# A change to a kernel

A Trainium2 kernel in raw Bass. Each change is traced through the code before it is run; then its result is given, and at the end why.

## The inputs

From the reference program:

~~~python
D_MODEL = 1024
BATCH = 1
SEQ = 256
DEPTH = 2
DEC_BATCH = 8
DEC_SEQ = 4
PAST_LEN = 2048
PAGE_SIZE = 128
HEAD_DIM = 64
MIX_WIDTH = D_MODEL
A_GROUPS = ((128, 1), (512, 4), (2048, 16))
A_HEADS_PER_GROUP = 2
A_HEADS = A_HEADS_PER_GROUP * len(A_GROUPS)
A_WIDTH = A_HEADS * HEAD_DIM
B_WIDTH = (MIX_WIDTH - A_WIDTH) // 2
C_WIDTH = MIX_WIDTH - A_WIDTH - B_WIDTH
C_HEADS = C_WIDTH // HEAD_DIM
CONV_WIDTH = 3
CHUNK = 128
BAND_BLOCK = 128
N_BUCKETS = 32
REL_MAX_DIST = 2048
PEER_HEADS = 8
N_KEYS = 128
N_EXPERTS = N_KEYS * N_KEYS
D_KEY = 256
TOPK_HALF = 16
TOPK = 16
PEER_BLOCK = 256
EPS = 1e-6
NEG = -1e30
SCALE = HEAD_DIM ** -0.5
IN_COLS = 3 * A_WIDTH + 3 * B_WIDTH + 2 * C_WIDTH
IN_SPLITS = (A_WIDTH, 2 * A_WIDTH, 3 * A_WIDTH, 3 * A_WIDTH + B_WIDTH, 3 * A_WIDTH + 2 * B_WIDTH,
             3 * A_WIDTH + 3 * B_WIDTH, 3 * A_WIDTH + 3 * B_WIDTH + C_WIDTH)
kernel_name = 'hymba_dilated_conv_gmlp_peer_step'
_drawn_inputs = setup_inputs
def setup_inputs(seed: int = 0) -> dict:
    key = jax.random.key(seed)
    ks = jax.random.split(key, 24)
    f32 = jnp.float32
    def nrm(k, shape, scale):
        return jax.random.normal(k, shape, f32) * scale
    return {
        'x_prompt': nrm(ks[0], (BATCH, SEQ, D_MODEL), 1.0),
        'x_sample': nrm(ks[1], (DEC_BATCH, DEC_SEQ, D_MODEL), 1.0),
        'cache_a_kv_w128': nrm(ks[2], (DEPTH, DEC_BATCH, min(A_GROUPS[0][0], PAST_LEN), 2, A_HEADS_PER_GROUP, HEAD_DIM), 1.0),
        'cache_a_kv_w512': nrm(ks[3], (DEPTH, DEC_BATCH, min(A_GROUPS[1][0], PAST_LEN), 2, A_HEADS_PER_GROUP, HEAD_DIM), 1.0),
        'cache_a_kv_w2048': nrm(ks[4], (DEPTH, DEC_BATCH, min(A_GROUPS[2][0], PAST_LEN), 2, A_HEADS_PER_GROUP, HEAD_DIM), 1.0),
        'state_b_conv': nrm(ks[5], (DEPTH, DEC_BATCH, CONV_WIDTH - 1, B_WIDTH), 1.0),
        'rel_bias': nrm(ks[6], (N_BUCKETS, A_HEADS), 0.5),
        'norm_mix': 1.0 + nrm(ks[7], (DEPTH, D_MODEL), 0.05),
        'w_in': nrm(ks[8], (DEPTH, D_MODEL, IN_COLS), D_MODEL ** -0.5),
        'q_norm': 1.0 + nrm(ks[9], (DEPTH, HEAD_DIM), 0.05),
        'k_norm': 1.0 + nrm(ks[10], (DEPTH, HEAD_DIM), 0.05),
        'conv_w': nrm(ks[11], (DEPTH, CONV_WIDTH, B_WIDTH), CONV_WIDTH ** -0.5),
        'c_v_norm': 1.0 + nrm(ks[12], (DEPTH, C_HEADS, HEAD_DIM), 0.05),
        'c_ws': nrm(ks[13], (DEPTH, C_HEADS, CHUNK, CHUNK), CHUNK ** -0.5),
        'c_bs': 1.0 + nrm(ks[14], (DEPTH, C_HEADS, CHUNK), 0.1),
        'w_out': nrm(ks[15], (DEPTH, MIX_WIDTH, D_MODEL), MIX_WIDTH ** -0.5),
        'norm_ffn': 1.0 + nrm(ks[16], (DEPTH, D_MODEL), 0.05),
        'peer_wq': nrm(ks[17], (DEPTH, D_MODEL, PEER_HEADS * D_KEY), D_MODEL ** -0.5),
        'peer_k1': nrm(ks[18], (DEPTH, N_KEYS, D_KEY // 2), (D_KEY // 2) ** -0.5),
        'peer_k2': nrm(ks[19], (DEPTH, N_KEYS, D_KEY // 2), (D_KEY // 2) ** -0.5),
        'peer_u': nrm(ks[20], (DEPTH, N_EXPERTS, D_MODEL), D_MODEL ** -0.5),
        'peer_v': nrm(ks[21], (DEPTH, N_EXPERTS, D_MODEL), 0.25),
    }
def setup_inputs(seed=0):
    import zlib
    import numpy as np
    out = dict(_drawn_inputs(seed))
    spreads = {}
    factors = {'q_norm': 5.394}
    for name, (base, spread) in spreads.items():
        noise = np.random.default_rng([zlib.crc32(name.encode()), seed]).standard_normal(out[name].shape)
        drawn = base * np.exp(spread * noise) if base else spread * noise
        out[name] = __import__('jax').numpy.asarray(drawn.astype(out[name].dtype))
    for name, factor in factors.items():
        out[name] = (out[name] * factor).astype(out[name].dtype)
    return out
~~~

## The kernel

This version passes the check below. Parts that the changes do not touch are left out, as marked.

~~~python
from contextlib import ExitStack
import numpy as np
import concourse.bass as bass
from concourse import mybir
F32 = mybir.dt.float32
U32 = mybir.dt.uint32
ACT = mybir.ActivationFunctionType
ALU = mybir.AluOpType
AX = mybir.AxisListType
P = 128
D = 1024
DEPTH = 2
SEQ = 256
NB, NT = 8, 4
NS = NB * NT
TOKENS = SEQ + NS
TILES = 3
ROWS = (P, P, NS)
T0 = (0, P, 2 * P)
HD = 64
GROUPS = ((128, 1), (512, 4), (2048, 16))
NG = len(GROUPS)
# ... lines 23 to 28 left out
KCH = D // P
TOK_W = 352
TOK = AW + CW
W_SLOT = KCH * TOK_W
PAIR = 2 * P
OUTS = ("A0", "A1", "B0", "B1", "q0", "q1", "q2", "k0", "k1", "k2", "AS", "BS", "xb0", "gc0", "xb1", "gc1",
        "T1", "T2", "u1", "u2", "mx0", "mx1", "gb0", "gb1")
BY_DVE = ("gc0", "gc1", "T2", "mx0", "mx1")
BY_ACT = tuple(n for n in OUTS if n not in BY_DVE or n == "T2")
CHUNKS = (("A", ("A0", "A1")), ("B", ("B0", "B1")), (0, ("q0", "q1")), (1, ("q2", "k0")), (2, ("k1", "k2")),
# ... lines 39 to 45 stand in the diff
REL_MAX = 2048
NEG = -1e30
EPS = 1e-6
SCALE = HD ** -0.5
PH = 8
NK = 128
NE = NK * NK
TOP = 16
PICKS = PH * TOP
GROUP = 2
# ... lines 56 to 83 stand in the diff
            if FIRST_WRING <= j < FIRST_QF and n >= COLS - BEFORE_W:
                continue
            break
        slot.append(j)
        before.append(last[j])
        count[j] += 1
        use.append(count[j])
        last[j] = n
# ... lines 92 to 99 left out
def shape_constants():
# ... lines 101 to 139 left out
    sixteen = np.tile(np.arange(TOP, dtype=np.float32), (P, 1))
# ... lines 141 to 144 left out
def trunk(nc, io):
    ctx = ExitStack()
    with ctx:
        def sb(name, shape, dt=F32):
            return ctx.enter_context(nc.sbuf_tensor(name, shape, dt))
        def sem(name):
            return ctx.enter_context(nc.semaphore(name))
        xr = sb("xr", [P, KCH, TOKENS])
        xn = sb("xn", [P, TILES, D])
        xt = sb("xt", [P, KCH, TOKENS])
        yt = sb("yt", [P, KCH, TOKENS])
        wring = sb("wring", [P, 2, W_SLOT])
# ... lines 157 to 160 left out
        sixteen = sb("sixteen", [P, TOP])
# ... lines 162 to 164 left out
        qf = sb("qf", [P, 16, TOKENS])
        scores = sb("scores", [P, 16 * NK])
        cand = sb("cand", [P, 16 * NK])
# ... lines 168 to 173 left out
        ktt = sb("ktt", [P, DEPTH, 2, NK])
# ... lines 175 to 190 left out
        ts = sb("ts", [P, PH, TOP])
# ... lines 192 to 194 left out
        tabf = junk[:, 512:768].rearrange("p (a k) -> p a k", a=2)
        pos = junk[:, 768:1024].rearrange("p (a k) -> p a k", a=2)
        eidx = sb("eidx", [P, PICKS])
        gmax = sb("gmax", [P, PH // 2])
        gsum = sb("gsum", [P, PH // 2])
        layer0 = sb("layer0", [P, 1])
        idx = sb("idx", [P, COLS], U32)
        gate = sb("gate", [P, COLS])
# ... lines 203 to 208 left out
        flat_xn = xn[:, :, :].rearrange("p i n -> p (i n)")
        flat_diag = diag[:, :, :].rearrange("p s n -> p (s n)")
        ring = [arena[:, 2 * D * j:2 * D * (j + 1)] for j in range(8)]
        ring += [flat_yt[:, 0:2 * D], flat_w[:, 0:2 * D], flat_w[:, 2 * D:4 * D], flat_qf[:, 0:2 * D], flat_qf[:, 2 * D:4 * D]]
        at = 0
# ... lines 214 to 251 left out
        bank = [ctx.enter_context(nc.psum_tensor(f"bank{i}", [P, 512], F32)) for i in range(8)]
        lg_ps = {1: (((0, 2), bank[4][:, 0:512]), ((1, 3), bank[5][:, 0:512]), ((4,), bank[6][:, 0:256]), ((5,), bank[7][:, 0:256])),
                 0: (((0, 2, 4), bank[3][:, 0:384]), ((1, 3, 5), bank[4][:, 0:384]))}
        new_ps = [bank[b][0:NS, 0:NG * NS].rearrange("p (h n) -> p h n", h=NG) for b in (7, 3)]
        old_ps = [bank[b][0:NS, 0:3 * P].rearrange("p (h n) -> p h n", h=3) for b in (7, 3)]
        prob_banks = {1: (bank[5], bank[6], bank[7]), 0: (bank[3], bank[4])}
        ya_bank = {1: bank[6], 0: bank[5]}
        pts_ps = bank[6][:, 0:HEADS * NS].rearrange("p (h n) -> p h n", h=HEADS)
        pte_ps = bank[6][:, 256:256 + HEADS * NS].rearrange("p (h n) -> p h n", h=HEADS)
# ... lines 261 to 267 stand in the diff
        mask_loaded, mix_ready = sem("mask_loaded"), sem("mix_ready")
        rel_ready, bias_ps, bias_wide, bias_sample = sem("rel_ready"), sem("bias_ps"), sem("bias_wide"), sem("bias_sample")
        skew_written, toep_loaded = sem("skew_written"), sem("toep_loaded")
        w_loaded = [sem("w_loaded0"), sem("w_loaded1")]
        sq_done, ms_ps, root_done, xt_done = sem("sq_done"), sem("ms_ps"), sem("root_done"), sem("xt_done")
        x_done, xs_ps, xs_done = sem("x_done"), sem("xs_ps"), sem("xs_done")
        in_ps, took_a, took_d = sem("in_ps"), sem("took_a"), sem("took_d")
        cv_sq, cv_mean, cv_root, vc_done = sem("cv_sq"), sem("cv_mean"), sem("cv_root"), sem("vc_done")
        qms_ps, qk_root, qk_done = sem("qms_ps"), sem("qk_root"), sem("qk_done")
        row_ps, row_copied, q_written = sem("row_ps"), sem("row_copied"), sem("q_written")
        k_in, v_in, q_in = [sem(f"k_in{j}") for j in range(4)], [sem(f"v_in{j}") for j in range(NB)], [sem(f"q_in{j}") for j in range(2)]
        kq_done, kq_summed, new_read = sem("kq_done"), sem("kq_summed"), sem("new_read")
        logit_ps, max_done, exp_done, prob_done = sem("logit_ps"), sem("max_done"), sem("exp_done"), sem("prob_done")
        probt_ps, probt_done, ya_ps, ya_done = sem("probt_ps"), sem("probt_done"), sem("ya_ps"), sem("ya_done")
        pnew_ps, pnew_done, pv_done, yas_done, yb_done = sem("pnew_ps"), sem("pnew_done"), sem("pv_done"), sem("yas_done"), sem("yb_done")
        rows_out, shift_out, y_out, conv_kept = sem("rows_out"), sem("shift_out"), sem("y_out"), sem("conv_kept")
        h_ps, h_done, hsq_done, hms_ps, hroot_done, ht_done = (
# ... lines 285 to 290 stand in the diff
        dot_done, diag_done, v_used = sem("dot_done"), sem("diag_done"), sem("v_used")
        N_ROWS = 2 + NG * NT + 2 + 1
        ident = ident2[:, 0, :]
# ... lines 294 to 300 stand in the diff
            return bank[(2, 0, 7)[i]]
        def out_bank(name):
            return bank[OUTS.index(name) % 3]
        def by_act(l, name):
            return len(BY_ACT) * l + BY_ACT.index(name) + 1
        def by_dve(l, name):
            return len(BY_DVE) * l + BY_DVE.index(name) + 1
        block = ctx.enter_context(nc.Block())
        @block.sync
        def _(sp):
            sp.dma_start(relb[0:N_BUCKETS, :], io["rel_bias"]).then_inc(const_loaded, 16)
            sp.dma_start(cprompt, io["c_prompt"]).then_inc(const_loaded, 16)
            sp.dma_start(cturn, io["c_turn"]).then_inc(const_loaded, 16)
            sp.dma_start(csample, io["c_sample"].rearrange("p (g t n) -> p g t n", g=NG, t=NT)).then_inc(const_loaded, 16)
            sp.dma_start(cother, io["c_other"]).then_inc(const_loaded, 16)
            sp.dma_start(ident2[:, :, :], io["c_ident"].rearrange("p (a n) -> p a n", a=2)).then_inc(const_loaded, 16)
            sp.dma_start(means[:, :, :], io["c_means"].rearrange("p (a n) -> p a n", a=2)).then_inc(const_loaded, 16)
            sp.dma_start(sixteen[:, :], io["c_sixteen"]).then_inc(const_loaded, 16)
            sp.dma_start(xr[:, :, :], io["x_cols"]).then_inc(x_loaded, 16)
            sp.dma_start(gains[:, :, :], io["gain_cols"]).then_inc(small_loaded, 16)
            def load_w(l, c):
                if c < N_IN:
                    which = CHUNKS[c][0]
                    if which in ("A", "B"):
                        dst, src = wring[:, c % 2, 0:KCH * TOK_W], io["w_tok"][l, 0 if which == "A" else 1]
                    else:
                        dst, src = wring[:, c % 2, 0:KCH * PAIR], io["w_col"][l, which]
                elif c < N_IN + N_OUT:
                    dst, src = wring[:, c % 2, 0:KCH * PAIR], io["w_out"][l, c - N_IN]
# ... lines 330 to 335 stand in the diff
                sp.dma_start(gcv[:, l, :], io["c_v_norm"].rearrange("l h d -> l (h d)")[l].partition_broadcast(P)).then_inc(small_loaded, 16)
                sp.dma_start(brow[:, l, :], io["c_bs"][l]).then_inc(small_loaded, 16)
                sp.dma_start(cwt[:, l, 0:2, :], io["conv_cols"][l, 0:2 * P].rearrange("(c p) j -> p c j", p=P)).then_inc(small_loaded, 16)
                sp.dma_start(cwt[0:64, l, 2, :], io["conv_cols"][l, 2 * P:BW]).then_inc(small_loaded, 16)
                sp.dma_start(cst[:, l, 0:2, :], io["state_cols"][l, 0:2 * P].rearrange("(c p) j -> p c j", p=P)).then_inc(small_loaded, 16)
                sp.dma_start(cst[0:64, l, 2, :], io["state_cols"][l, 2 * P:BW]).then_inc(small_loaded, 16)
                sp.dma_start(ktt[:, l, :, :], io["key_cols"][l]).then_inc(small_loaded, 16)
            for l in range(DEPTH):
                if l:
                    sp.wait_ge(v_used, COLS * (l - 1) + LAST_WRING + 1)
                    load_w(l, 0)
                    load_w(l, 1)
# ... lines 348 to 359 stand in the diff
                    sp.dma_start(io["y_prompt"][0, i * P:(i + 1) * P], xn[:, i, :]).then_inc(y_out, 16)
                else:
                    sp.dma_start(io["y_sample"].rearrange("b t d -> (b t) d"), xn[0:NS, 2, :]).then_inc(y_out, 16)
            sp.wait_ge(y_out, 48)
            sp.wait_ge(shift_out, 16 * 3 * NB * DEPTH)
            sp.wait_ge(rows_out, 16 * N_ROWS * DEPTH)
        @block.gpsimd
        def _(pool):
            pool.wait_ge(bias_wide, 1)
            pool.dma_start(skew.rearrange("h p n -> p h n"), wide[:, :, :]).then_inc(skew_written, 16)
            for l in range(DEPTH):
                pool.dma_start(wmt[:, l, :, :], io["mix_cols"][l]).then_inc(mask_loaded, 16)
            pool.wait_ge(wss_clear, 1)
            for l in range(DEPTH):
                for b in range(NB):
                    r = slice(b * NT, b * NT + NT)
                    pool.dma_start(wss[r, l, :, r], io["mix_cols"][l, 0:NT, :, 0:NT]).then_inc(mask_loaded, 16)
# ... lines 377 to 379 left out
            def load_k(l, b):
                pool.dma_start(kc[:, b % 4], io["cache_rows"][l, b, 0]).then_inc(k_in[b % 4], 16)
            def load_v(l, b):
                pool.dma_start(vc[b], io["cache_rows"][l, b, 1]).then_inc(v_in[b], 16)
            def load_q(b):
                pool.dma_start(qbs[b % 2], qrows.rearrange("(b t) n -> b t n", t=NT)[b].partition_broadcast(P)).then_inc(q_in[b % 2], 16)
            for l in range(0, DEPTH):
                if l:
                    pool.wait_ge(v_used, COLS * l)
# ... lines 389 to 418 left out
                pool.dma_start(io["k_cols"][l], kt[:, :, 0:SEQ]).then_inc(rows_out, 16)
                pool.wait_ge(vc_done, 2 * (l + 1))
                pool.dma_start(io["v_rows"][l].rearrange("(i p) n -> p i n", p=P), tok[:, 0:2, 0:AW]).then_inc(rows_out, 16)
                pool.dma_start(io["chunk_v"].rearrange("l b t h d -> l (b t) (h d)")[l], tok[0:NS, 2, AW:TOK]).then_inc(rows_out, 16)
                pool.wait_ge(row_copied, 2 * l + 2)
                out_s = [io["kvs128"], io["kvs512"], io["kvs2048"]]
                for g, (win, _) in enumerate(GROUPS):
                    for t in range(NT):
                        pool.dma_start(out_s[g].rearrange("l b r k h d -> l b r k (h d)")[l, :, win - NT + t],
                                       kvn[t:NS:NT, :, g * P:g * P + P]).then_inc(rows_out, 16)
                pool.wait_ge(conv_kept, l + 1)
                pool.dma_start(io["conv_rows"][l, 0:2 * P].rearrange("(c p) j -> p c j", p=P), crt[:, 0:2, :]).then_inc(rows_out, 16)
                pool.dma_start(io["conv_rows"][l, 2 * P:BW], crt[0:64, 2, :]).then_inc(rows_out, 16)
# ... lines 432 to 443 stand in the diff
                        out=ring[j], out_offset=None, in_=io["peer_uv"],
                        in_offset=bass.IndirectOffsetOnAxis(ap=idx[:, n:n + 1], axis=0)).then_inc(row_in[j], 16)
        @block.scalar
        def _(a):
# ... lines 448 to 452 left out
            def norm_square(l, i):
                a.activation(xt[:, :, cols_of(i)], xr[:, :, cols_of(i)], ACT.Square).then_inc(sq_done, 1)
            def norm_root(l, i):
                a.wait_ge(ms_ps, 3 * l + i + 1)
                a.activation(rs[:, cols_of(i)], ms_bank(i)[:, 0:ROWS[i]], ACT.Sqrt, bias=eps[:, 0:1]).then_inc(root_done, 1)
            def y_copy(l, i):
                b0 = 4 + 2 * (i % 2)
                a.wait_ge(v_used, COLS * l + GROUP * TILE_END[i])
# ... lines 461 to 474 left out
            def tok_out(l, name):
# ... lines 476 to 479 left out
                if name[0] == "A":
                    a.activation(vals[0:r, 0:TOK_W], b[0:r, 0:TOK_W], ACT.Copy).then_inc(took_a, 1)
# ... lines 482 to 493 left out
            def qk_out(l, j):
# ... lines 495 to 498 left out
                a.activation(sqb[:, j, :], b[:, 0:TOKENS], ACT.Square).then_inc(took_a, 1)
            def qk_sqrt(l, j):
                a.wait_ge(qms_ps, 6 * l + j + 1)
                a.activation(sqb[:, j, :], bank[ms_of[j]][:, 0:TOKENS], ACT.Sqrt, bias=eps[:, 0:1]).then_inc(qk_root, 1)
            def col_out(l, name, dst, func=ACT.Copy):
                w = dst.shape[0]
                a.wait_ge(in_ps, len(OUTS) * l + OUTS.index(name) + 1)
                a.activation(dst, out_bank(name)[0:w, 0:TOKENS], func).then_inc(took_a, 1)
# ... lines 507 to 521 left out
            def ya_copy(l, slot, q):
                a.wait_ge(ya_ps, 2 * l + slot + 1)
                a.activation(yt[:, 0:3, q * P:q * P + P],
                             ya_bank[q][:, 0:384].rearrange("p (g n) -> p g n", g=NG), ACT.Copy).then_inc(ya_done, 1)
# ... lines 526 to 531 left out
            def h_square(l, j):
                a.wait_ge(h_done, 8 * l + j + 1)
                a.activation(xt[:, j, :], xr[:, j, :], ACT.Square).then_inc(hsq_done, 1)
            def xn_copy(l, i):
                b0 = (4, 6, 2)[i]
                a.wait_ge(xn_ps, 3 * l + i + 1)
# ... lines 538 to 553 stand in the diff
                for n in range(c0, c1):
                    a.activation(weight[:, n:n + 1], act[:, n:n + 1], ACT.Copy, scale=gate[:, n:n + 1])
                a.drain()
                if c1 > 16:
                    a.wait_ge(v_used, COLS * l + c1 - 16)
                for n in range(c0, c1):
# ... lines 560 to 573 stand in the diff
                        norm_square(l, i)
                    for i in range(TILES):
                        norm_root(l, i)
                    a.wait_ge(skew_written, 16)
# ... lines 578 to 599 left out
                a.activation(qrow, bank[6][0:NS, 0:AW], ACT.Copy).then_inc(row_copied, 1)
# ... lines 601 to 611 left out
                a.activation(kvn[:, 0, :], bank[6][0:NS, 0:AW], ACT.Copy).then_inc(row_copied, 1)
# ... lines 613 to 618 left out
                a.activation(gu[64:128, 0, :], out_bank("T1")[64:128, 0:TOKENS], ACT.Gelu_apprx_tanh).then_inc(took_a, 1)
# ... lines 620 to 622 left out
                a.activation(gt[0:64, 2, :], out_bank("T2")[64:128, 0:TOKENS], ACT.Copy).then_inc(took_a, 1)
# ... lines 624 to 637 left out
                a.activation(pte[0:NS, :, :], pte_ps[0:NS], ACT.Copy).then_inc(probt_done, 1)
                a.wait_ge(pnew_ps, l + 1)
                a.activation(pnew[:, :, :], pnew_sum, ACT.Copy).then_inc(pnew_done, 1)
                for j in range(KCH):
                    h_square(l, j)
                    if j == 3:
# ... lines 644 to 669 stand in the diff
                        xn_copy(l, 1)
                        xn_copy(l, 2)
                    for i in range(2):
                        if b == TILE_END[i] + 2:
# ... lines 674 to 680 left out
        def _(v):
# ... lines 682 to 689 left out
            v.tensor_tensor(relt, relb[:, :].unsqueeze(2).broadcast_to([N_BUCKETS + 1, HEADS, P]),
                            cturn.unsqueeze(1).broadcast_to([N_BUCKETS + 1, HEADS, P]), ALU.mult).then_inc(rel_ready, 1)
# ... lines 692 to 706 left out
            def cv_means(l, n, tiles):
# ... lines 708 to 712 left out
                v.tensor_scalar(h, h, 1.0 / HD, EPS, ALU.mult, ALU.add).then_inc(cv_mean, 1)
# ... lines 714 to 745 left out
            def read_logits(l, q):
                n = P * (q + 1)
                for heads, b in lg_ps[q]:
                    k = len(heads)
                    hs = slice(heads[0], heads[-1] + 1, 2)
                    v.scalar_tensor_tensor(out=lgp[:, q, hs, 0:n], in0=b.rearrange("p (h n) -> p h n", h=k),
                                           scalar=SCALE, in1=toep[:, hs, 2 * P - n:2 * P], op0=ALU.mult, op1=ALU.add)
            def softmax_max(l, slot, n, rows, logits):
# ... lines 754 to 760 left out
                v.tensor_tensor(dmax[0:rows, :].rearrange("p (g h) -> p g h", h=2),
                                nall[0:rows, :].unsqueeze(1).broadcast_to([rows, NG, 2]),
                                nmax[0:rows, :].rearrange("p (g h) -> p g h", h=2), ALU.subtract).then_inc(max_done, 1)
            def softmax_share(l, slot, n, rows, logits):
# ... lines 765 to 776 left out
                v.tensor_tensor(lg, lg, part[0:rows, :].unsqueeze(2).broadcast_to([rows, HEADS, n]), ALU.mult).then_inc(prob_done, 1)
            def conv_in(l, ch, name):
# ... lines 779 to 783 left out
                v.tensor_tensor(zs[0:w, ch, :, 2:6], b[0:w, SEQ:TOKENS].rearrange("p (b t) -> p b t", b=NB),
                                xbt[0:w, ch, SEQ:TOKENS].rearrange("p (b t) -> p b t", b=NB), ALU.mult).then_inc(took_d, 1)
# ... lines 786 to 804 left out
            def mixed(l, i):
                b = out_bank("mx0" if i == 0 else "mx1")
                at_, r, c = 3 * P if i == 2 else 0, ROWS[i], cols_of(i)
                m = b[:, at_:at_ + 3 * r].rearrange("p (c n) -> p c n", c=3)
                v.tensor_tensor(yt[64:128, 5, c], m[64:128, 0, :], gu[64:128, 0, c], ALU.mult)
                last = v.tensor_tensor(yt[:, 6:8, c], m[:, 1:3, :], gu[:, 1:3, c], ALU.mult)
                if i != 1:
# ... lines 812 to 869 stand in the diff
                v.drain()
                v.tensor_copy(tabf[:, :, ps], tab[:, :, ps])
# ... lines 872 to 883 stand in the diff
                    v.tensor_reduce(pos[:, key, ps], buf.rearrange("p (n a) -> p n a", a=TOP), AX.X, ALU.add)
                v.drain()
# ... lines 886 to 901 stand in the diff
                    j = SLOT_OF[n]
                    v.wait_ge(row_in[j], 16 * (USES[j] * l + USE[n]))
                    last = v.scalar_tensor_tensor(out=ring[j][:, 0:D], in0=ring[j][:, 0:D], scalar=1.0, in1=xn[:, i, :],
                                                  op0=ALU.mult, op1=ALU.mult, accum_out=hid[:, n:n + 1])
                last.then_inc(dot_done, 1)
            v.wait_ge(small_loaded, 16 * (1 + 7 * DEPTH))
            for l in range(0, DEPTH):
# ... lines 909 to 967 left out
                v.tensor_tensor(yt[0:64, 5, :], acc[0:64, 2, :], gt[0:64, 2, :], ALU.mult).then_inc(yb_done, 1)
# ... lines 969 to 974 left out
                for j in range(KCH):
                    v.wait_ge(h_ps, 8 * l + j + 1)
                    v.tensor_tensor(xr[:, j, :], bank[j % 3][:, 0:TOKENS], xr[:, j, :], ALU.add).then_inc(h_done, 1)
# ... lines 978 to 980 left out
                for k in range(KCH):
                    v.scalar_tensor_tensor(out=xt[:, k, :], in0=xr[:, k, :], scalar=gains[:, l, KCH + k:KCH + k + 1], in1=rs[:, :],
                                           op0=ALU.mult, op1=ALU.mult).then_inc(ht_done, 1)
                route_top(l, 0)
                route_merge(l, 0)
# ... lines 986 to 991 stand in the diff
                        v.wait_ge(xn_done, 3 * l + 3)
                    dots(l, b)
                    for p in range(1, NP):
                        if b == TOP_AFTER[p]:
                            route_top(l, p)
                        if b == MERGE_AFTER[p]:
# ... lines 998 to 1007 left out
        def _(pe):
            pe.wait_ge(rel_ready, 1)
            for h in range(HEADS):
                pe.matmul(bank[h][:, 0:PITCH], relw[:, h, :], cprompt[:, h // 2, :], start=True, stop=True).then_inc(bias_ps, 1)
# ... lines 1012 to 1102 left out
            def mix(l, i):
# ... lines 1104 to 1107 left out
                for c in range(3):
                    o = out_bank(name)[:, at_ + c * r:at_ + (c + 1) * r]
                    h0, h1 = (0, 1) if c == 0 else (2 * c - 1, 2 * c + 1)
                    b = brow[:, l, 0:P] if i < 2 else brow[:, l, 0:NT].unsqueeze(1).broadcast_to([CH, NB, NT])
                    pe.matmul(o[64 if c == 0 else 0:128, :], pick_head[:, h0:h1, :].rearrange("k h d -> k (h d)"), b, start=True, stop=False)
                    for h in range(h0, h1):
                        rows = slice(64 * ((h + 1) % 2), 64 * ((h + 1) % 2) + 64)
                        wt = wmt[:, l, h, :] if i < 2 else wss[:, l, h, :]
                        last = pe.matmul(o[rows, :], tok[0:r, i, AW + h * HD:AW + h * HD + HD], wt, start=False, stop=True)
                if i != 1:
# ... lines 1118 to 1145 stand in the diff
                for k in range(KCH):
                    o = bank[b0 + k // 4][:, k % 4 * P:(k % 4 + 1) * P]
                    if i < 2:
                        last = pe.transpose(o, xt[:, k, cols_of(i)], ident)
                    else:
# ... lines 1151 to 1159 left out
            def add_rows(l, n, i, last_one):
                b0, r = 4 + 2 * (i % 2), ROWS[i]
                pe.wait_ge(diag_done, COLS * l + n + 1)
# ... lines 1163 to 1166 left out
            for l in range(0, DEPTH):
# ... lines 1168 to 1249 left out
                for j in range(KCH):
                    c = N_IN + j // 2
                    w = wring[:, c % 2, 0:KCH * PAIR].rearrange("p (k n) -> p k n", k=KCH)
                    pe.wait_ge(w_loaded[c % 2], 16 * (N_W // 2 * l + c // 2 + 1))
                    if j >= 3:
                        pe.wait_ge(h_done, 8 * l + j - 2)
                    for k in range(KCH):
                        last = pe.matmul(bank[j % 3][:, 0:TOKENS], w[:, k, (j % 2) * P:(j % 2 + 1) * P], yt[:, k, :], start=(k == 0), stop=(k == KCH - 1))
                    last.then_inc(h_ps, 1)
                    if j >= 2:
                        pe.wait_ge(hsq_done, 8 * l + j - 1)
                        pe.matmul(bank[3][:, 0:TOKENS], means[:, 0, :], xt[:, j - 2, :], start=(j == 2), stop=False)
                for k in (KCH - 2, KCH - 1):
# ... lines 1263 to 1298 stand in the diff
                        token_rows(l, 1)
                        token_rows(l, 2)
                    if end:
                        if i == 0:
# ... lines 1303 to 1363 left out
def kernel(**inputs):
# ... lines 1365 to 1368 left out
    io = {name: nc.dram_tensor(name, a.shape, F32, kind="ExternalInput").ap() for name, a in arrays.items()}
    for name, shape in _OUTS:
        io[name] = nc.dram_tensor(name, shape, F32, kind="ExternalOutput").ap()
# ... lines 1372 to 1374 left out
~~~

## The check

Each version is built for the chip and then run in the instruction-level simulator with its race detector on. The run must end, and the outputs must be finite and agree with the reference within bounds. A version can fail by a data race, a semaphore race, a deadlock, NaN or inf, wrong values, a read of memory that it has not written, or a refusal by the build. The simulator fills memory that was never written with NaN and refuses most reads of bytes that still belong to an earlier tile. The race detector takes semaphore waits and drains, with what follows from them, as order. Queue order serves between TensorE's matmuls and transposes, except in the row-tile case below; on another engine it does not order a compute instruction's write after an earlier compute instruction's read, whatever the distance. It also counts as data races, when nothing orders them, two engines on one PSUM bank and 32-partition quadrant, reads included; two matmuls from different row tiles of one tiling mode into one bank and quadrant; and two Pool instructions in which different Q7 cores both read or both write the same 16 partitions, the cores being counted from each operand's start partition. A wait on an engine's compute instruction covers its earlier compute instructions. Most reads of SBUF or PSUM bytes last written under another tensor's name are refused, padding included.

## Change 1, to the kernel above

~~~diff
--- before.py
+++ after.py
@@ -39,7 +39,7 @@
           ("A", ("AS",)), ("B", ("BS",)), (3, ("xb0", "gc0")), (4, ("xb1", "gc1")), (5, ("T1", "T2")),
           (6, ("u1", "u2")), (7, ("gb0", "gb1")))
 N_IN, N_OUT, N_Q = len(CHUNKS), 4, 8
-N_W = N_IN + N_OUT + N_Q
+N_W = N_IN + N_OUT + 2
 CHUNK_OF = {name: c for c, (_, names) in enumerate(CHUNKS) for name in names}
 IN_DONE = [OUTS.index(names[-1]) + 1 for _, names in CHUNKS]
 N_BUCKETS = 32
@@ -56,28 +56,30 @@
 COLS = 2 * PICKS + PICKS // 4
 GROUPS_A_LAYER = COLS // GROUP
 TILE_END = (2 * PICKS // 2 // GROUP, 2 * PICKS // GROUP, COLS // GROUP)
-PART_HEADS = 2
-PART_COLS = PART_HEADS * TOP
-NP = COLS // PART_COLS
-TOP_AFTER = (None, None, 7, 19, 31, 43, 55, 71, 83)
-MERGE_AFTER = (None, 1, 10, 22, 34, 46, 58, 74, 86)
-PICK_AFTER = (None, 3, 14, 26, 38, 50, 62, 78, 90)
-GATE_AFTER = (None, 5, 17, 29, 41, 53, 65, 81, 93)
-COPY_AFTER = (None, None, None, None, 6, 18, 30, 42, 54)
+PARTS = ((0, 0, 1), (0, 1, 1), (0, 2, 2), (0, 4, 2), (0, 6, 2), (1, 0, 2), (1, 2, 2), (1, 4, 2), (1, 6, 2), (2, 0, 2))
+NP = len(PARTS)
+COL0 = (0, 16, 32, 64, 96, 128, 160, 192, 224, 256)
+PART_AT = {c: p for p, c in enumerate(COL0)}
+TOP_AFTER = (None, None, 1, 7, 19, 31, 43, 55, 71, 83)
+MERGE_AFTER = (None, None, 3, 10, 22, 34, 46, 58, 74, 86)
+PICK_AFTER = (None, None, 5, 14, 26, 38, 50, 62, 78, 90)
+GATE_AFTER = (None, 0, 6, 17, 29, 41, 53, 65, 81, 93)
+COPY_AFTER = (None, None, None, None, None, 15, 18, 30, 42, 54)
+QUERY_AT = {1: (5, 0), 3: (5, 1), 5: (6, 0), 7: (6, 1), 9: (7, 0), 11: (7, 1)}
 XN_GROUP = 58
 PITCH = 384
 LOW = -3.0e38
 SLOTS = 13
-PLAIN = 9
+SLOT_ORDER = (0, 1, 8, 9, 10, 2, 3, 4, 5, 6, 7, 11, 12)
 FIRST_WRING, FIRST_QF = 9, 11
-BEFORE_QF = 22
+BEFORE_QF = 30
 BEFORE_W = 24
 def slot_table():
     slot, before, use, count, last = [], [], [], [0] * SLOTS, [None] * SLOTS
     at = 0
     for n in range(COLS):
         while True:
-            j = at % SLOTS
+            j = SLOT_ORDER[at % SLOTS]
             at += 1
             if j >= FIRST_QF and n < BEFORE_QF:
                 continue
@@ -261,7 +263,7 @@
         pnew_sum = bank[7][:, 0:NG * NS].rearrange("p (g n) -> p g n", g=NG)
         pv_sum = bank[3][:, 0:NG * NS * 2].rearrange("p (g h n) -> p g h n", g=NG, h=2)
         ms_of = (3, 4, 5, 3, 4, 5)
-        score_bank = (6, 7, 6, 7, 0, 1, 2, 3, 6)
+        score_bank = (6, 7, 6, 7, 6, 0, 1, 2, 3, 7)
         skew = nc.dram_tensor("skew", (HEADS, P, PITCH), F32, kind="Internal").ap()
         qrows = nc.dram_tensor("qrows", (NS, AW), F32, kind="Internal").ap()
         x_loaded, const_loaded, wss_clear, small_loaded = sem("x_loaded"), sem("const_loaded"), sem("wss_clear"), sem("small_loaded")
@@ -285,6 +287,7 @@
             sem("h_ps"), sem("h_done"), sem("hsq_done"), sem("hms_ps"), sem("hroot_done"), sem("ht_done"))
         xn_ps, xn_done = sem("xn_ps"), sem("xn_done")
         qf_ps, qf_done = sem("qf_ps"), sem("qf_done")
+        wq_loaded = [sem(f"wq_loaded{c}") for c in range(2, N_Q)]
         score_ps, score_done, pick_done, gexp_done, idx_done, gate_done = (
             sem("score_ps"), sem("score_done"), sem("pick_done"), sem("gexp_done"), sem("idx_done"), sem("gate_done"))
         row_in = [sem(f"row_in{j}") for j in range(SLOTS)]
@@ -294,7 +297,8 @@
         def tile_of(group):
             return 0 if group < TILE_END[0] else 1 if group < TILE_END[1] else 2
         def region(p):
-            return 512 * (p % 4), 512 * (p % 4) + 512
+            _, h0, heads = PARTS[p]
+            return 2 * NK * h0, 2 * NK * (h0 + heads)
         def cols_of(i):
             return slice(T0[i], T0[i] + ROWS[i])
         def ms_bank(i):
@@ -330,6 +334,8 @@
                 else:
                     dst, src = wring[:, c % 2, 0:KCH * PAIR], io["peer_wq"][l, c - N_IN - N_OUT]
                 sp.dma_start(dst, src).then_inc(w_loaded[c % 2], 16)
+            def load_q(l, chunk):
+                sp.dma_start(ring[chunk], io["peer_wq"][l, chunk]).then_inc(wq_loaded[chunk - 2], 16)
             load_w(0, 0)
             load_w(0, 1)
             for l in range(DEPTH):
@@ -348,12 +354,14 @@
                 for c in range(2, N_IN + 2):
                     sp.wait_ge(in_ps, len(OUTS) * l + IN_DONE[c - 2])
                     load_w(l, c)
-                for c in range(N_IN + 2, N_IN + N_OUT + 2):
+                for c in range(N_IN + 2, N_W):
                     sp.wait_ge(h_ps, 8 * l + 2 * (c - 2 - N_IN + 1))
                     load_w(l, c)
-                for c in range(N_IN + N_OUT + 2, N_W):
-                    sp.wait_ge(qf_ps, 16 * l + 2 * (c - 2 - N_IN - N_OUT + 1))
-                    load_w(l, c)
+                    if c == N_IN + 2:
+                        sp.wait_ge(rows_out, 16 * N_ROWS * (l + 1))
+                    load_q(l, c - N_IN)
+                load_q(l, 6)
+                load_q(l, 7)
             for i in range(TILES):
                 sp.wait_ge(x_done, 3 * (DEPTH - 1) + i + 1)
                 if i < 2:
@@ -432,12 +440,14 @@
                 pool.wait_ge(rows_out, 16 * N_ROWS * (l + 1))
                 for n in range(COLS):
                     j = SLOT_OF[n]
-                    if n % PART_COLS == 0:
-                        pool.wait_ge(idx_done, NP * l + n // PART_COLS + 1)
+                    if n in PART_AT:
+                        pool.wait_ge(idx_done, NP * l + PART_AT[n] + 1)
                     if BEFORE[n] is not None:
                         pool.wait_ge(v_used, COLS * l + BEFORE[n] + 1)
                     elif j == FIRST_WRING:
-                        pool.wait_ge(qf_ps, 16 * (l + 1))
+                        pool.wait_ge(qf_ps, 16 * l + 4)
+                    elif 2 <= j < N_Q:
+                        pool.wait_ge(qf_ps, 16 * l + 2 * j + 2)
                     elif j == FIRST_QF:
                         pool.wait_ge(score_ps, NP * (l + 1))
                     pool.indirect_dma_start(
@@ -538,16 +548,15 @@
                 for half in range(2):
                     last = a.activation(xn[:, i, 512 * half:512 * half + 512], bank[b0 + half][:, :], ACT.Copy)
                 last.then_inc(xn_done, 1)
-            def qf_copy(l, chunk):
-                for j in range(2):
-                    a.wait_ge(qf_ps, 16 * l + 2 * chunk + j + 1)
-                    a.activation(qf[:, 2 * chunk + j, :], bank[2 * (chunk % 2) + j][:, 0:TOKENS], ACT.Copy).then_inc(qf_done, 1)
+            def qf_copy(l, chunk, j):
+                a.wait_ge(qf_ps, 16 * l + 2 * chunk + j + 1)
+                a.activation(qf[:, 2 * chunk + j, :], bank[2 * (chunk % 2) + j][:, 0:TOKENS], ACT.Copy).then_inc(qf_done, 1)
             def weigh(l, b):
                 c0, c1 = GROUP * b, GROUP * b + GROUP
                 w = P if tile_of(b) < 2 else NS
                 mask = ident2[:, 0 if tile_of(b) < 2 else 1, 0:w]
-                if b % (PART_COLS // GROUP) == 0:
-                    a.wait_ge(gate_done, NP * l + b * GROUP // PART_COLS + 1)
+                if c0 in PART_AT:
+                    a.wait_ge(gate_done, NP * l + PART_AT[c0] + 1)
                 a.wait_ge(dot_done, GROUPS_A_LAYER * l + b + 1)
                 a.activation(act[:, c0:c1], hid[:, c0:c1], ACT.Gelu_apprx_tanh)
                 a.drain()
@@ -560,14 +569,14 @@
                     a.activation(diag[:, n % 16, 0:w], mask, ACT.Copy, scale=weight[:, n:n + 1]).then_inc(diag_done, 1)
             def score_copy(l, p):
                 a.wait_ge(score_ps, NP * l + p + 1)
-                if p >= 4:
+                if p >= 5:
                     a.wait_ge(idx_done, NP * l + p - 3)
                 c0, c1 = region(p)
-                a.activation(scores[:, c0:c1], bank[score_bank[p]][:, :], ACT.Copy).then_inc(score_done, 1)
+                a.activation(scores[:, c0:c1], bank[score_bank[p]][:, 0:c1 - c0], ACT.Copy).then_inc(score_done, 1)
             def gate_exp(l, p):
                 a.wait_ge(pick_done, NP * l + p + 1)
-                h0 = PART_HEADS * (p % 4)
-                a.activation(ts[:, h0:h0 + 2, :], ts[:, h0:h0 + 2, :], ACT.Exp).then_inc(gexp_done, 1)
+                _, h0, heads = PARTS[p]
+                a.activation(ts[:, h0:h0 + heads, :], ts[:, h0:h0 + heads, :], ACT.Exp).then_inc(gexp_done, 1)
             for l in range(0, DEPTH):
                 if l == 0:
                     for i in range(TILES):
@@ -644,26 +653,35 @@
                         shift(l, 7)
                 a.wait_ge(hms_ps, l + 1)
                 a.activation(rs[:, :], bank[3][:, 0:TOKENS], ACT.Sqrt, bias=eps[:, 0:1]).then_inc(hroot_done, 1)
-                qf_copy(l, 0)
+                qf_copy(l, 0, 0)
+                qf_copy(l, 0, 1)
+                score_copy(l, 0)
                 xn_copy(l, 0)
-                qf_copy(l, 1)
-                score_copy(l, 0)
-                qf_copy(l, 2)
+                qf_copy(l, 1, 0)
+                qf_copy(l, 1, 1)
+                score_copy(l, 1)
+                qf_copy(l, 2, 0)
+                qf_copy(l, 2, 1)
                 gate_exp(l, 0)
-                qf_copy(l, 3)
-                score_copy(l, 1)
-                qf_copy(l, 4)
-                qf_copy(l, 5)
+                qf_copy(l, 3, 0)
+                qf_copy(l, 3, 1)
                 score_copy(l, 2)
-                qf_copy(l, 6)
-                qf_copy(l, 7)
-                score_copy(l, 3)
+                qf_copy(l, 4, 0)
+                qf_copy(l, 4, 1)
+                gate_exp(l, 1)
                 for b in range(GROUPS_A_LAYER):
                     weigh(l, b)
-                    for p in range(4, NP):
+                    if b in QUERY_AT:
+                        chunk, j = QUERY_AT[b]
+                        qf_copy(l, chunk, j)
+                    if b == 4:
+                        score_copy(l, 3)
+                    if b == 12:
+                        score_copy(l, 4)
+                    for p in range(5, NP):
                         if b == COPY_AFTER[p]:
                             score_copy(l, p)
-                    for p in range(1, NP):
+                    for p in range(2, NP):
                         if b == PICK_AFTER[p]:
                             gate_exp(l, p)
                     if b == XN_GROUP + 1:
@@ -812,58 +830,59 @@
                     last.then_inc(took_d, 1)
             def part_views(p):
                 c0, c1 = region(p)
-                h0 = PART_HEADS * (p % 4)
-                return scores[:, c0:c1], cand[:, c0:c1], slice(2 * h0, 2 * h0 + 4), slice(h0, h0 + 2), slice(TOP * h0, TOP * h0 + PART_COLS)
+                _, h0, heads = PARTS[p]
+                h1 = h0 + heads
+                return scores[:, c0:c1], cand[:, c0:c1], slice(2 * h0, 2 * h1), slice(h0, h1), slice(TOP * h0, TOP * h1), heads
             def route_top(l, p):
-                sc, ca, js, _, _ = part_views(p)
-                s3, c3 = (t.rearrange("p (j n) -> p j n", j=4) for t in (sc, ca))
+                sc, ca, js, _, _, heads = part_views(p)
+                s3, c3 = (t.rearrange("p (j n) -> p j n", n=NK) for t in (sc, ca))
                 top_, topi_ = top[:, js, :], topi[:, js, :]
                 v.drain()
                 v.wait_ge(score_done, NP * l + p + 1)
-                for j in range(4):
+                for j in range(2 * heads):
                     v.max(top_[:, j, 0:8], s3[:, j, :])
                 v.drain()
-                for j in range(4):
+                for j in range(2 * heads):
                     v.max_index(topi_[:, j, 0:8], top_[:, j, 0:8], s3[:, j, :])
                     v.match_replace(c3[:, j, :], top_[:, j, 0:8], s3[:, j, :], LOW)
                 v.drain()
-                for j in range(4):
+                for j in range(2 * heads):
                     v.max(top_[:, j, 8:16], c3[:, j, :])
                 v.drain()
             def route_merge(l, p):
-                sc, ca, js, hs, _ = part_views(p)
-                c3 = ca.rearrange("p (j n) -> p j n", j=4)
+                sc, ca, js, hs, _, heads = part_views(p)
+                c3 = ca.rearrange("p (j n) -> p j n", n=NK)
                 top_, topi_, topf_, ts_, ti_ = top[:, js, :], topi[:, js, :], topf[:, js, :], ts[:, hs, :], ti[:, hs, :]
-                for j in range(4):
+                for j in range(2 * heads):
                     v.max_index(topi_[:, j, 8:16], top_[:, j, 8:16], c3[:, j, :])
                 v.drain()
                 v.tensor_copy(topf_, topi_)
                 t4 = top_.rearrange("p (h s) k -> p h s k", s=2)
-                pair = ca.rearrange("p (h a b) -> p h a b", h=2, a=TOP)
-                for h in range(2):
+                pair = ca.rearrange("p (h a b) -> p h a b", h=heads, a=TOP)
+                for h in range(heads):
                     v.tensor_tensor(pair[:, h], t4[:, h, 0, :].unsqueeze(2).broadcast_to([P, TOP, TOP]),
                                     t4[:, h, 1, :].unsqueeze(1).broadcast_to([P, TOP, TOP]), ALU.add)
                 v.drain()
-                p3, q3 = (t.rearrange("p (h n) -> p h n", h=2) for t in (ca, sc))
-                for h in range(2):
+                p3, q3 = (t.rearrange("p (h n) -> p h n", h=heads) for t in (ca, sc))
+                for h in range(heads):
                     v.max(ts_[:, h, 0:8], p3[:, h, :])
                 v.drain()
-                for h in range(2):
+                for h in range(heads):
                     v.max_index(ti_[:, h, 0:8], ts_[:, h, 0:8], p3[:, h, :])
                     v.match_replace(q3[:, h, :], ts_[:, h, 0:8], p3[:, h, :], LOW)
                 v.drain()
-                for h in range(2):
+                for h in range(heads):
                     v.max(ts_[:, h, 8:16], q3[:, h, :])
                 v.drain()
             def route_pick(l, p):
-                sc, ca, js, hs, ps = part_views(p)
-                q3 = sc.rearrange("p (h n) -> p h n", h=2)
+                sc, ca, js, hs, ps, heads = part_views(p)
+                q3 = sc.rearrange("p (h n) -> p h n", h=heads)
                 topf_, ts_, ti_ = topf[:, js, :], ts[:, hs, :], ti[:, hs, :]
-                for h in range(2):
+                for h in range(heads):
                     v.max_index(ti_[:, h, 8:16], ts_[:, h, 8:16], q3[:, h, :])
-                v.tensor_copy(gmax[:, 0:2], ts_[:, :, 0])
-                v.drain()
-                v.tensor_tensor(ts_, ts_, gmax[:, 0:2].unsqueeze(2).broadcast_to([P, 2, TOP]), ALU.subtract).then_inc(pick_done, 1)
+                v.tensor_copy(gmax[:, 0:heads], ts_[:, :, 0])
+                v.drain()
+                v.tensor_tensor(ts_, ts_, gmax[:, 0:heads].unsqueeze(2).broadcast_to([P, heads, TOP]), ALU.subtract).then_inc(pick_done, 1)
                 tif = ti_.rearrange("p h k -> p (h k)")
                 v.tensor_scalar(tab[:, 0, ps], tif, 4, None, ALU.logical_shift_right)
                 v.tensor_scalar(tab[:, 1, ps], tif, 15, None, ALU.bitwise_and)
@@ -872,12 +891,12 @@
                 v.drain()
                 f4 = topf_.rearrange("p (h s) k -> p h s k", s=2)
                 for key, buf in ((0, sc), (1, ca)):
-                    v.tensor_tensor(buf.rearrange("p (n a) -> p n a", a=TOP), sixteen[:, :].unsqueeze(1).broadcast_to([P, PART_COLS, TOP]),
-                                    tabf[:, key, ps].unsqueeze(2).broadcast_to([P, PART_COLS, TOP]), ALU.is_equal)
+                    v.tensor_tensor(buf.rearrange("p (n a) -> p n a", a=TOP), sixteen[:, :].unsqueeze(1).broadcast_to([P, heads * TOP, TOP]),
+                                    tabf[:, key, ps].unsqueeze(2).broadcast_to([P, heads * TOP, TOP]), ALU.is_equal)
                 v.drain()
                 for key, buf in ((0, sc), (1, ca)):
-                    hot = buf.rearrange("p (h k a) -> p h k a", h=2, k=TOP)
-                    for h in range(2):
+                    hot = buf.rearrange("p (h k a) -> p h k a", h=heads, k=TOP)
+                    for h in range(heads):
                         v.tensor_tensor(hot[:, h], hot[:, h], f4[:, h, key, :].unsqueeze(1).broadcast_to([P, TOP, TOP]), ALU.mult)
                 v.drain()
                 for key, buf in ((0, sc), (1, ca)):
@@ -886,16 +905,17 @@
                 v.scalar_tensor_tensor(out=eidx[:, ps], in0=pos[:, 0, ps], scalar=float(NK), in1=pos[:, 1, ps],
                                        op0=ALU.mult, op1=ALU.add)
                 v.drain()
-                v.tensor_scalar(idx[:, PART_COLS * p:PART_COLS * (p + 1)], eidx[:, ps], layer0[:, :], None, ALU.add).then_inc(idx_done, 1)
+                v.tensor_scalar(idx[:, COL0[p]:COL0[p] + heads * TOP], eidx[:, ps], layer0[:, :], None, ALU.add).then_inc(idx_done, 1)
             def route_gate(l, p):
-                ts_ = ts[:, part_views(p)[3], :]
+                _, _, _, hs, _, heads = part_views(p)
+                ts_ = ts[:, hs, :]
                 v.wait_ge(gexp_done, NP * l + p + 1)
-                v.tensor_reduce(gsum[:, 0:2], ts_, AX.X, ALU.add)
-                v.drain()
-                v.reciprocal(gsum[:, 0:2], gsum[:, 0:2])
-                v.drain()
-                v.tensor_tensor(gate[:, PART_COLS * p:PART_COLS * (p + 1)].rearrange("p (h k) -> p h k", h=2), ts_,
-                                gsum[:, 0:2].unsqueeze(2).broadcast_to([P, 2, TOP]), ALU.mult).then_inc(gate_done, 1)
+                v.tensor_reduce(gsum[:, 0:heads], ts_, AX.X, ALU.add)
+                v.drain()
+                v.reciprocal(gsum[:, 0:heads], gsum[:, 0:heads])
+                v.drain()
+                v.tensor_tensor(gate[:, COL0[p]:COL0[p] + heads * TOP].rearrange("p (h k) -> p h k", h=heads), ts_,
+                                gsum[:, 0:heads].unsqueeze(2).broadcast_to([P, heads, TOP]), ALU.mult).then_inc(gate_done, 1)
             def dots(l, b):
                 i = tile_of(b)
                 for n in range(GROUP * b, GROUP * b + GROUP):
@@ -986,6 +1006,8 @@
                 route_pick(l, 0)
                 route_top(l, 1)
                 route_gate(l, 0)
+                route_merge(l, 1)
+                route_pick(l, 1)
                 v.wait_ge(xn_done, 3 * l + 1)
                 for b in range(GROUPS_A_LAYER):
                     if b == TILE_END[0]:
@@ -1118,28 +1140,31 @@
                     last.then_inc(in_ps, 1)
             def score(l, p):
                 o = bank[score_bank[p]]
-                if p == NP - 1:
+                i, h0, heads = PARTS[p]
+                if i == 2:
                     for q in range(4):
                         for j in range(4):
                             last = pe.matmul(o[NS * q:NS * q + NS, j * P:(j + 1) * P], qf[:, 4 * q + j, SEQ:TOKENS], ktt[:, l, j % 2, :],
                                              start=True, stop=True)
                 else:
-                    for j in range(4):
-                        last = pe.matmul(o[:, j * P:(j + 1) * P], qf[:, 4 * (p % 4) + j, T0[p // 4]:T0[p // 4] + P], ktt[:, l, j % 2, :],
+                    for j in range(2 * heads):
+                        last = pe.matmul(o[:, j * P:(j + 1) * P], qf[:, 2 * h0 + j, cols_of(i)], ktt[:, l, j % 2, :],
                                          start=True, stop=True)
                 last.then_inc(score_ps, 1)
-            def queries(l, chunk):
-                c = N_IN + N_OUT + chunk
-                w = wring[:, c % 2, 0:KCH * PAIR].rearrange("p (k n) -> p k n", k=KCH)
-                pe.wait_ge(w_loaded[c % 2], 16 * (N_W // 2 * l + c // 2 + 1))
-                for j in range(2):
-                    if chunk >= 2:
-                        pe.wait_ge(qf_done, 16 * l + 2 * (chunk - 2) + j + 1)
-                    for k in range(KCH):
-                        if chunk == 0 and j == 0:
-                            pe.wait_ge(ht_done, 8 * l + k + 1)
-                        last = pe.matmul(bank[2 * (chunk % 2) + j][:, 0:TOKENS], w[:, k, j * P:j * P + P], xt[:, k, :],
-                                         start=(k == 0), stop=(k == KCH - 1))
+            def queries(l, chunk, j, ks=range(KCH)):
+                if chunk < 2:
+                    w = wring[:, chunk, 0:KCH * PAIR].rearrange("p (k n) -> p k n", k=KCH)
+                    pe.wait_ge(w_loaded[chunk], 16 * N_W // 2 * (l + 1))
+                else:
+                    w = ring[chunk].rearrange("p (k n) -> p k n", k=KCH)
+                    pe.wait_ge(wq_loaded[chunk - 2], 16 * (l + 1))
+                    pe.wait_ge(qf_done, 16 * l + 2 * (chunk - 2) + j + 1)
+                for k in ks:
+                    if chunk == 0 and j == 0:
+                        pe.wait_ge(ht_done, 8 * l + k + 1)
+                    last = pe.matmul(bank[2 * (chunk % 2) + j][:, 0:TOKENS], w[:, k, j * P:j * P + P], xt[:, k, :],
+                                     start=(k == 0), stop=(k == KCH - 1))
+                if k == KCH - 1:
                     last.then_inc(qf_ps, 1)
             def token_rows(l, i):
                 b0 = (4, 6, 2)[i]
@@ -1263,36 +1288,47 @@
                     pe.wait_ge(hsq_done, 8 * l + k + 1)
                     last = pe.matmul(bank[3][:, 0:TOKENS], means[:, 0, :], xt[:, k, :], start=False, stop=(k == KCH - 1))
                 last.then_inc(hms_ps, 1)
-                queries(l, 0)
+                queries(l, 0, 0)
+                queries(l, 0, 1)
                 token_rows(l, 0)
-                queries(l, 1)
-                pe.wait_ge(qf_done, 16 * l + 4)
+                pe.wait_ge(qf_done, 16 * l + 2)
                 score(l, 0)
+                queries(l, 1, 0)
+                queries(l, 1, 1)
                 pe.wait_ge(xn_done, 3 * l + 1)
                 open_y(l, 0)
-                queries(l, 2)
-                queries(l, 3)
+                pe.wait_ge(qf_done, 16 * l + 4)
+                score(l, 1)
+                queries(l, 2, 0)
+                queries(l, 2, 1)
+                queries(l, 3, 0)
+                queries(l, 3, 1)
                 pe.wait_ge(qf_done, 16 * l + 8)
-                score(l, 1)
-                queries(l, 4)
-                queries(l, 5)
-                pe.wait_ge(qf_done, 16 * l + 12)
                 pe.wait_ge(score_done, NP * l + 1)
                 score(l, 2)
-                queries(l, 6)
-                queries(l, 7)
-                pe.wait_ge(qf_done, 16 * l + 16)
-                pe.wait_ge(score_done, NP * l + 2)
-                score(l, 3)
+                queries(l, 4, 0)
+                queries(l, 4, 1)
                 for n in range(COLS):
                     i = tile_of(n // GROUP)
                     end = (n + 1) % GROUP == 0 and (n + 1) // GROUP in TILE_END
                     add_rows(l, n, i, end)
-                    if n == 1:
-                        for p in range(4, NP - 1):
+                    b = n // GROUP
+                    if n % GROUP and b in QUERY_AT:
+                        queries(l, *QUERY_AT[b], range(KCH // 2, KCH))
+                    elif n % GROUP and b + 1 in QUERY_AT:
+                        queries(l, *QUERY_AT[b + 1], range(0, KCH // 2))
+                    if n == GROUP * 5 - 1:
+                        pe.wait_ge(qf_done, 16 * l + 12)
+                        pe.wait_ge(score_done, NP * l + 2)
+                        score(l, 3)
+                    if n == GROUP * 13 - 1:
+                        pe.wait_ge(qf_done, 16 * l + 16)
+                        pe.wait_ge(score_done, NP * l + 3)
+                        score(l, 4)
+                        for p in range(5, NP - 1):
                             score(l, p)
-                    if n == 3:
-                        pe.wait_ge(score_done, NP * l + 3)
+                    if n == GROUP * 14 - 1:
+                        pe.wait_ge(score_done, NP * l + 4)
                         score(l, NP - 1)
                     if n == GROUP * XN_GROUP:
                         pe.wait_ge(score_done, NP * (l + 1))
~~~

### Trace

1. Hunks in order.
 - `N_W = N_IN + N_OUT + 2`; PARTS/COL0/PART_AT replace PART_COLS; new AFTER tables; QUERY_AT; SLOT_ORDER; BEFORE_QF = 30.
 - `score_bank` has ten entries. `wq_loaded` adds six semaphores. `region(p)` comes from PARTS.
 - SP: `load_q` writes `ring[chunk]` (arena, chunks 2..7); `load_w` ends at N_W.
 - Pool: idx_done per PART_AT; the first gather into slot 9 waits `qf_ps` 16l+4, slots 2..7 wait 2j+2.
 - ACT: qf_copy per half; weigh, score_copy, gate_exp and their order.
 - DVE: route_* take `heads`; parts 0 and 1 are routed before dots.
 - PE: score, queries with `ks`, new order.

2. Counts. CHUNKS: A, B, 0, 1, 2, AS, BS, 3, 4, 5, 6, 7 = 12, so N_IN = 12 and N_W = 18. Chunks per parity: 9 a layer. `16 * N_W // 2 * (l + 1)` = 144(l+1), and 9 loads × 16 = 144. h chunks c = 12..15 wait 16·(9l + c//2 + 1): c = 12 gives 9l+7, the seventh even load. Chunks 16 and 17 are the ninth. Correct.

3. load_w for c = 14..17 waits h_ps 8l + 2(c−13): 2, 4, 6, 8. Chunk 16 overwrites slot 0 after h_ps 6, when chunk 14 (j = 4, 5) has been read. Chunk 17 waits 8. Correct. `c - N_IN` is 2..5, then 6 and 7: all six chunks load. Size: ring[j] is 2·D = 2048 floats and KCH·PAIR = 8·256 = 2048. Fits.

4. Is the arena free when load_q writes it? SP waits `rows_out` 16·N_ROWS·(l+1) before the first load_q, the same value Pool waited for before gathers. That covers Pool's output DMAs. The arena also holds buffers such as kt, tok and part of vc whose last compute readers must be done: h_ps 8l+4 stands before it. The h matmuls need complete yt, all heads, so attention and gating precede. Does a DVE reader of the arena trail yt? `conv_kept` precedes rows_out. `pnew` and the PV work feed yt. `shift` by ACT at h_square 3 reads unseen buffers; its semaphore is `shift_out`, whose lines are partly left out. Gathers formerly followed idx_done, which orders after much more than h_ps. Could a late ACT instruction touch arena bytes after h_ps 4? `shift(l, 7)` is issued among h_square. Its `shift_out` counts 3·NB per layer, which is DMA from the cache rows to output, probably DRAM to DRAM. The layout lines are omitted; not guessed.

5. Can rows_out deadlock? Pool issues row outputs before its gather loop with waits that do not need queries. SP waits on them before chunks 3.. (c = 15) load, so h matmuls stall but the waits printed among Pool's outputs are vc_done, row_copied, conv_kept. No cycle shows.

6. Slot table. at = 0..: order 0, 1, 8, then 9, 10, then 2..7, then 11, 12 are skipped while n < 30. n = 0→0, 1→1, 2→8, 3→9, 4→10, 5→2, 6→3, 7→4, 8→5, 9→6, 10→7; n = 11→0 ... 21→7; 22→0, 23→1, 24→8, 25→9, 26→10, 27→2, 28→3, 29→4, 30→5, 31→6, 32→7, 33→11, 34→12. The ring has 13 entries: 0..7 arena, 8 yt, 9/10 wring, 11/12 qf.

7. Slot 9 at n = 3 waits qf_ps 16l+4: chunks 0 and 1, both in wring, have been read. w slots: flat_w is 2·W_SLOT = 2·2816 = 5632 wide; slot 9 = [0, 2048), slot 10 = [2048, 4096). Chunk 1 in wring[:,1] occupies [2816, 4864); its reads end by qf_ps 4. Slot 10 comes after on Pool. Fine. Slot 8 (yt) at n = 2 precedes that wait: yt's last reader is the h matmuls, before idx_done. idx_done follows score, hence PE order covers it.

8. Slots 2..7: wait 2j+2: j = 2 gives 6, chunk 2's two halves. Is `elif` reached? BEFORE is None on first use in this layer. j = 7 needs 16. And the DMA of wq into the slot is ordered by wq_loaded through PE's qf_ps. Slots 0 and 1 hold no query weights.

9. Deadlock check of QUERY_AT. Gather n = 8 (slot 5) waits qf_ps 12; chunk 5 halves come from PE at b = 0/1 and 2/3. QUERY_AT 1:(5,0): at b = 0, n = 1, `queries(5,0, 0..3)`; at b = 1, n = 3, `4..7`. Chunk 5 half 1: b = 2 (n = 5) and b = 3 (n = 7). add_rows n = 7 needs diag 8 and row 7 (slot 4, wait 10, before the loop). So qf_ps 12 arrives after n = 7, gather 8 is possible. Gather 9 (slot 6) waits 14: (6,0) at b = 4, 5 (n = 9, 11), (6,1) at b = 6, 7 (n = 13, 15). But PE's `add_rows(l, 9)` comes before n = 9's first half and waits `diag_done` 10. diag for n = 9 needs `dot_done` for b = 4, and dots(l, 4) waits `row_in[6]`, gather n = 9. Gather 9 waits qf_ps 16l+14, given only after PE's n = 15. Is that a cycle?

10. Recount: slot 5 for n = 8 needs 2·5+2 = 12, met after n = 7. n = 8 goes. n = 9 in slot 6 needs 14. On PE qf_ps at that time is 12 (10 before the loop plus two). To reach 14 PE must pass add_rows for n = 8..15. add_rows(8) waits diag_done ≥ COLS·l + 9; weigh(4) waits `dot_done` for group 4, which covers n = 8 and 9. dots(4) waits `row_in[j]` with j = SLOT_OF[9].

11. Is SLOT_OF[9] surely 6? The while body prints: skip j ≥ 11 for n < 30; skip 9 or 10 only for n ≥ COLS − 24 = 264. Between these hunks the code runs continuously at lines 80 to 84 except that the diff's visible part ends at `continue`, followed by the `FIRST_WRING <= j < FIRST_QF` test at line 83. The two tests stand back to back, so index 9 of SLOT_ORDER gives j = 6. `last[6]` is None at n = 9, and `elif 2 <= j < N_Q` holds for 6. The lines after the table (92 to 99) are left out, but `pool` uses SLOT_OF and BEFORE under the names whose lists were just built.

12. The cycle in full, layer 0: Pool stands at n = 9 on `pool.wait_ge(qf_ps, 16 * l + 2 * j + 2)` = 14. DVE stands in `dots(l, 4)` at n = 9 on `row_in[6]`. ACT stands in `weigh(l, 4)` on `dot_done` 5, so diag_done stays 8. PE stands in `add_rows(l, 8)` on `diag_done` 9, with qf_ps = 12. Could another source raise qf_ps? It is raised only in queries, on PE's one queue, and (6,1) is finished at n = 15. Nothing breaks the ring.

13. Are earlier stations passed? PE's prologue: score(2) on bank 6 waits score_done 1. Chunk 2 waits qf_done 2, ACT copies in that order. Chunk 4 in banks 0, 1 waits qf_done 6. ACT's gate_exp(1) needs pick_done 2, which DVE gives in route_pick(1) after score_copy(1). score(3) on bank 7 would come at n = 9, behind the stall. Gathers 0..8 go: idx_done 1 suffices for columns 0..15.

14. Early races: chunk 1's half 1 writes bank 3, which ACT's root copy read; chunk 0's ht_done waits order that. open_y(0) uses banks 4 and 5 after xn_done 1; score(0) uses bank 6, untouched by token_rows(0). Part 0 and part 1 regions are [0, 256) and [256, 512), disjoint in `scores` and `cand`. `ps` is [0, 16) and [16, 32). Operands keep their kinds; `bank[...][:, 0:c1-c0]` is 256 wide, as scored.

15. Weighing. The arena write by load_q before all old readers is only a possible race, resting on an omitted layout. The ring of waits at column 9 is certain on every schedule, since row 9's slot holds query chunk 6, whose reading is placed after rows 8 to 15 are added. The expected end is a hang in layer 0.

Verdict before the run: it deadlocks (chance of passing: 4 in 100).

### Result

The version deadlocked.

~~~text
DeadlockException: Deadlock detected!
simulate(): machine quiescent with 28 timeline(s) still parked — deadlock:
  core 0 I-118: parked on SemWait { wait: SyncWait { sync_type: semaphore, id: 205, ant_name: Some("v_used"), wait_mode: sem_ge_imm, wait_value: Some(261), wait_reg: None }, receive_overhead_ns: 0 }
  core 0 I-2881: parked on SemWait { wait: SyncWait { sync_type: semaphore, id: 203, ant_name: Some("dot_done"), wait_mode: sem_ge_imm, wait_value: Some(5), wait_reg: None }, receive_overhead_ns: 8 }
  core 0 I-290: parked on SemWait { wait: SyncWait { sync_type: semaphore, id: 176, ant_name: Some("qf_ps"), wait_mode: sem_ge_imm, wait_value: Some(14), wait_reg: None }, receive_overhead_ns: 8 }
  core 0 I-6242: parked on SemWait { wait: SyncWait { sync_type: semaphore, id: 196, ant_name: Some("row_in6"), wait_mode: sem_ge_imm, wait_value: Some(16), wait_reg: None }, receive_overhead_ns: 7 }
[cut]
~~~

## Trying a fix

Steps 9 to 12 found it. Pool (I-290) waits for qf_ps 14 before gather 9 into slot 6; DVE (I-6242) waits for row_in6 16, ACT (I-2881) for dot_done 5. PE reaches 14 only after column 15. A repair must keep slots 6 and 7 unused until gathers 16 and 24.

~~~diff
--- before.py
+++ after.py
@@ -67,4 +67,5 @@
 COPY_AFTER = (None, None, None, None, None, 15, 18, 30, 42, 54)
 QUERY_AT = {1: (5, 0), 3: (5, 1), 5: (6, 0), 7: (6, 1), 9: (7, 0), 11: (7, 1)}
+QUERY_READ = {chunk: GROUP * (b + 1) for b, (chunk, half) in QUERY_AT.items()}
 XN_GROUP = 58
 PITCH = 384
@@ -82,4 +83,6 @@
             j = SLOT_ORDER[at % SLOTS]
             at += 1
+            if n < QUERY_READ.get(j, 0):
+                continue
             if j >= FIRST_QF and n < BEFORE_QF:
                 continue
~~~

Slots 5, 6 and 7 open at columns 8, 16 and 24, after the query halves read at columns 7, 15 and 23. Their first gathers become 8, 18 and 29; column 9 reuses slot 0 after v_used 1. Slot 11 comes at 30, slot 12 at 31, after the last score at column 27. The main risk is a race that the hang hid: query weights loaded into the arena before an old reader, on an omitted layout. Chance of passing: 77 in 100.

The patched version passed the check.

The run confirms the patch: row 9 takes slot 0 and both layers end (on the chip it was not run). It cures the fault and keeps the query loads and halves in the loop. It gives up the early use of slots 6 and 7, so fewer gathers can be in flight there. "A repair must keep slots 6 and 7 unused" is too strong: earlier query halves on PE would also do. The race forecast from a left-out layout did not show.

## Why change 1 failed

The deciding rule is from the code: a gather may not wait for a query that PE issues behind that gather's own row, or behind another row of its group, since `dots` and `weigh` go by groups. PE stood at row 8, which needs row 9. Before the change, all `queries` stood before PE's row loop, and the first gather into slot 9 waited for `16 * (l + 1)`. A chip would hang too, since these are in-order queues and real semaphores; not run.

The trace in hindsight. The forecast was right, and by the real cause; steps 9 to 12 decided it. Steps 4 and 11 have false details. Step 4: "h_ps 8l+4 stands before it"; the first `load_q` comes at c = 14, after `8 * l + 2`. Step 11: "test at line 83"; that is the `continue`, and the test is line 84 of the earlier file. Step 4's doubt about old readers of the arena rested on left-out layout. The patched version loads chunks 2 to 7 at the same point and passes the race detector, so the check finds no race there; this says nothing of a chip.

To carry over. When work is moved into a pipelined loop and frees ring slots there, tabulate for each slot the first row that uses it and the row after which its release is issued. In the queue of the engine that issues it, the release must come before any wait that needs that row or one sharing its group.
